# Two-layer forward pass: spatial gating, stick-breaking attention, mLSTM and MLPs

A Trainium2 kernel in Tile, and a series of changes to it. Each change is traced through the code, then its result is given.

The kernel runs 512 tokens of width 1024 through an even layer (spatial gating and stick-breaking attention), an MLP, an odd mLSTM layer and a second MLP. Most large products are three matmuls over high and low float32r parts, summed in PSUM by `mm3`; the attention scores take two, with both query parts stacked in `qs`; ScalarE, VectorE and GpSimd handle activations, norms and scans. Weights arrive in the order of `wall`, with the two `wv0` blocks put in at `V0`: `w_fetch` loads and splits each block into one of six `wh`/`wl` slots, and `w_take` hands blocks out in the same order. PSUM's eight banks are divided among tags `A` (2), `B` (3), `C` (2) and `O` (1), and `xhi`/`xlo` hold the transposed activations. Tile derives the ordering between engines from tile accesses and grants a slot once the earlier tile in it is released.

## The kernel

This version passes the check below.

~~~python
import itertools
from contextlib import ExitStack
import numpy as np
import concourse.bacc as bacc
import concourse.bass as bass
import concourse.tile as tile
from concourse import mybir
from concourse.bass_utils import run_bass_kernel_spmd
from concourse.masks import make_identity
F32 = mybir.dt.float32
F32R = mybir.dt.float32r
BF16 = mybir.dt.bfloat16
AF = mybir.ActivationFunctionType
ALU = mybir.AluOpType
AX = mybir.AxisListType
P = 128
T = 512
NT = 4
D = 1024
KT = 8
EPS = 1e-6
NEG = -1e30
PC = {}
_o = 0
for _n, _w in (("mixg0", 8), ("qng", 1), ("kng", 1),
               ("ong", 8), ("convw", 32), ("convb", 8), ("sgb", 8)):
    PC[_n] = (_o, _o + _w)
    _o += _w
PCOLS = _o
def _col(v):
    return np.ascontiguousarray(v.reshape(-1, P).T)
def prepare(i):
    f = lambda n: np.asarray(i[n])
    x = f("x")[0]
    hu = []
    def act_cols(w, c0, width):
        per = 1024 // width
        t = w[:, c0:c0 + width].reshape(KT // per, per, P, width)
        for a in range(KT // per):
            hu.append(t[a].transpose(1, 0, 2).reshape(P, 1024))
    def stat_cols(w, c0):
        hu.append(w[:, c0:c0 + P].reshape(KT, P, P).transpose(1, 0, 2).reshape(P, 1024))
    def rows(w):
        for a in range(w.shape[0] // P):
            hu.append(w[a * P:(a + 1) * P])
    def mlp(l):
        w1, w2 = f("mlp_w1")[l], f("mlp_w2")[l]
        for g in range(8):
            for ft in range(4):
                stat_cols(w1, (4 * g + ft) * P)
            rows(w2[g * 512:(g + 1) * 512])
    ew, ow = f("ev_w_in")[0], f("od_w_in")[0]
    for c0 in (512, 0, 1536, 1024, 2048):
        act_cols(ew, c0, 512)
    rows(f("ev_w_out")[0])
    mlp(0)
    for h in range(4):
        if h != 1:
            act_cols(ow, 1024 + 256 * max(h, 1), 256)
        act_cols(ow, 2048 + 256 * h, 256)
        stat_cols(ow, 128 * h)
        stat_cols(ow, 512 + 128 * h)
    rows(f("od_w_out")[0])
    mlp(1)
    par = np.zeros((P, PCOLS), np.float32)
    def put(n, a):
        par[:a.shape[0], PC[n][0]:PC[n][1]] = a
    put("mixg0", _col(f("mix_norm_g")[0]))
    put("qng", np.tile(f("sb_q_norm_g")[0], 2)[:, None])
    put("kng", np.tile(f("sb_k_norm_g")[0], 2)[:, None])
    put("ong", _col(f("od_out_norm_g")[0]))
    put("convw", f("od_conv_w")[0].reshape(4, 8, P).transpose(2, 1, 0).reshape(P, 32))
    put("convb", _col(f("od_conv_b")[0]))
    put("sgb", f("sg_b")[0].T)
    v0 = np.concatenate([ow[:, 1024:1280], ow[:, 3072:3080]], 1)
    v0 = v0.reshape(2, 4, P, 264).transpose(0, 2, 1, 3).reshape(2, P, 1056)
    gains = [f("mlp_norm_g")[0], f("mix_norm_g")[1], f("mlp_norm_g")[1]]
    grow = np.stack([np.broadcast_to(g, (P, D)) for g in gains])
    gbias = np.broadcast_to(np.concatenate([f("od_i_b")[0], f("od_f_b")[0]]), (P, 8))
    sgw = f("sg_w")[0].transpose(2, 0, 1).reshape(P, 8 * P)
    lngb = np.stack([np.broadcast_to(f("sg_ln_g")[0], (P, 512)), np.broadcast_to(f("sg_ln_b")[0], (P, 512))], 1)
    s = np.arange(P)
    cm = np.zeros((P, 3 * P), np.float32)
    cm[:, 0:P] = np.where(s[None, :] < s[:, None], 0.0, NEG)
    cm[:, P:2 * P] = np.where(s[None, :] >= s[:, None], 0.0, NEG)
    cm[:, 2 * P:3 * P] = (s[None, :] >= s[:, None])
    return {
        "x": np.ascontiguousarray(x.reshape(NT, P, D)),
        "xT": np.ascontiguousarray(x.T.reshape(KT, P, NT, P).transpose(2, 1, 0, 3)),
        "wall": np.stack(hu),
        "par": par, "wv0": np.ascontiguousarray(v0), "grow": np.ascontiguousarray(grow), "gbias": np.ascontiguousarray(gbias), "sgw": np.ascontiguousarray(sgw), "lngb": np.ascontiguousarray(lngb), "cm": cm,
    }
def program(tc, I, O, dbg=None):
    nc = tc.nc
    with ExitStack() as ctx:
        _program(ctx, tc, nc, I, O, dbg or {})
def _program(ctx, tc, nc, I, O, dbg):
    pool = lambda n, b=1: ctx.enter_context(tc.tile_pool(name=n, bufs=b))
    act, dve, pe, gp = nc.scalar, nc.vector, nc.tensor, nc.gpsimd
    f = lambda t: t.bitcast(F32)
    const = pool("const")
    wpool = pool("w")
    xpool = pool("x")
    st = pool("st", 2)
    ps = ctx.enter_context(tc.tile_pool(name="ps", bufs=1, space=bass.MemoryType.PSUM))
    NB = {"A": 2, "B": 3, "C": 2, "O": 1}
    cnt = [0]
    def bank(tag, dt=F32):
        cnt[0] += 1
        return ps.tile([P, 512], dt, name=f"ps{tag}{cnt[0]}", tag=f"ps{tag}", bufs=NB[tag])
    def sm(w, name, bufs=4):
        cnt[0] += 1
        return st.tile([P, w], F32, name=f"{name}{cnt[0]}", tag=name, bufs=bufs)
    wall = I["wall"]
    n_hu = wall.shape[0] + 2
    V0 = 20 + 8 + 64
    wq = []
    LA = 6
    def w_fetch():
        i = len(wq)
        if i < 4:
            raw = ld.tile([P, 1024], F32, name=f"wr{i}", tag="wr0", bufs=4)
        else:
            raw = wpool.tile([P, 1056], F32, name=f"wr{i}", tag="wr", bufs=2)
        hi = wpool.tile([P, 1056], F32R, name=f"wh{i}", tag="wh", bufs=6)
        lo = wpool.tile([P, 1056], F32R, name=f"wl{i}", tag="wl", bufs=6)
        n = 1056 if 0 <= i - V0 < 2 else 1024
        src = I["wv0"][i - V0] if n == 1056 else wall[i if i < V0 else i - 2]
        nc.sync.dma_start(out=raw[:, :n], in_=src)
        act.activation(hi[:, :n], raw[:, :n], AF.Copy)
        dve.tensor_tensor(lo[:, :n], raw[:, :n], f(hi[:, :n]), op=ALU.subtract)
        wq.append((hi, lo))
    wpos = [0]
    def w_take(n):
        a = wpos[0]
        wpos[0] += n
        while len(wq) < min(n_hu, wpos[0] + LA):
            w_fetch()
        return wq[a:a + n]
    par = const.tile([P, PCOLS], F32, name="par")
    nc.sync.dma_start(out=par, in_=I["par"])
    pc = lambda n, k=0, w=1: par[:, PC[n][0] + k:PC[n][0] + k + w]
    xhi = xpool.tile([P, KT, T], F32R, name="xhi")
    xlo = xpool.tile([P, KT, T], F32R, name="xlo")
    xs = [xpool.tile([P, D], F32, name=f"xres{t}") for t in range(NT)]
    r1 = [None] * NT
    r2 = [None] * NT
    er2 = [None] * NT
    def tts(t):
        return slice(t * P, (t + 1) * P)
    def stats(t, want):
        a = sm(2, "ssq")
        for hf in range(2):
            j = junk.tile([P, 512], F32, name=f"jk{cnt[0]}_{hf}", tag="jk", bufs=1)
            act.activation(j, xs[t][:, hf * 512:(hf + 1) * 512], AF.Square, accum_out=a[:, hf:hf + 1])
        ms = sm(1, "ms")
        dve.tensor_tensor(ms, a[:, 0:1], a[:, 1:2], op=ALU.add)
        me = sm(1, "me")
        dve.tensor_scalar(me, ms, 1.0 / D, EPS, op0=ALU.mult, op1=ALU.add)
        if want == "r2":
            r = sm(1, "r2")
            dve.reciprocal(r, me)
            r2[t] = r
        else:
            r = sm(1, "r1")
            gp.tensor_tensor(r, me, nhalf[:, 0:1], op=ALU.pow)
            r1[t] = r
            if want == "r1e":
                e = sm(1, "er2")
                dve.tensor_scalar(e, me, EPS, None, op0=ALU.mult)
                er2[t] = e
    def split_scaled(dhi, dlo, src, g):
        act.activation(dhi, src, AF.Copy, scale=g)
        dve.scalar_tensor_tensor(dlo, src, g, f(dhi), op0=ALU.mult, op1=ALU.subtract)
    def split(dhi, dlo, src):
        act.activation(dhi, src, AF.Copy)
        dve.tensor_tensor(dlo, src, f(dhi), op=ALU.subtract)
    def x_transpose(t, tr, gb):
        for q in range(2):
            c = slice(q * 512, (q + 1) * 512)
            xg = tr.tile([P, 512], F32, name=f"xg{cnt[0]}", tag="xg", bufs=2)
            gp.tensor_tensor(xg, xs[t][:, c], gb[:, c], op=ALU.mult)
            b = bank("B")
            for k in range(4):
                pe.transpose(b[:, k * P:(k + 1) * P], xg[:, k * P:(k + 1) * P], ident)
            split(xhi[:, 4 * q:4 * q + 4, tts(t)], xlo[:, 4 * q:4 * q + 4, tts(t)], b.rearrange("p (k t) -> p k t", k=4))
    def mm3(out, lh, ll, rh, rl, first, last):
        pe.matmul(out, lhsT=lh, rhs=rh, start=first, stop=False)
        pe.matmul(out, lhsT=lh, rhs=rl, start=False, stop=False)
        pe.matmul(out, lhsT=ll, rhs=rh, start=False, stop=last)
    junk = pool("junk")
    nhalf = const.tile([P, 8], F32, name="nhalf")
    dve.memset(nhalf, -0.5)
    warm = sm(8, "warm")
    act.activation(warm, nhalf, AF.Gelu_apprx_tanh)
    g3 = pc("mixg0", 0, KT).unsqueeze(2).to_broadcast([P, KT, P])
    with tc.tile_pool(name="ld", bufs=1) as ld:
        xr = []
        for t in range(NT):
            xr.append(ld.tile([P, KT, P], F32, name=f"xTr{t}"))
            nc.sync.dma_start(out=xr[t], in_=I["xT"][t])
            if t == 0:
                w_fetch()
                w_fetch()
                w_fetch()
                w_fetch()
            (dve if t == 0 else gp).tensor_tensor(xr[t], xr[t], g3, op=ALU.mult)
            split(xhi[:, :, tts(t)], xlo[:, :, tts(t)], xr[t])
        for t in range(NT):
            nc.sync.dma_start(out=xs[t], in_=I["x"][t])
            stats(t, "r1e")
    ident = const.tile([P, P], F32, name="ident")
    make_identity(nc, ident)
    identb = const.tile([P, P], BF16, name="identb")
    dve.tensor_copy(identb, ident)
    maskb = const.tile([P, P], BF16, name="maskb")
    tags = itertools.cycle("AAO")
    def act_chunk(hus, per, width, evac, tags=tags):
        for t in range(NT):
            b = bank(next(tags))
            for kt in range(KT):
                hi, lo = hus[kt // per]
                o = (kt % per) * width
                mm3(b[:, :width], xhi[:, kt, tts(t)], xlo[:, kt, tts(t)], hi[:, o:o + width], lo[:, o:o + width],
                    kt == 0, kt == KT - 1)
            evac(t, b[:, :width])
    def w_out(nk, hus, yh, yl):
        for t in range(NT):
            for hf in range(2):
                b = bank("A")
                for k in range(nk):
                    hi, lo = hus[k]
                    mm3(b, yh(k, t), yl(k, t), hi[:, hf * 512:(hf + 1) * 512], lo[:, hf * 512:(hf + 1) * 512],
                        k == 0, k == nk - 1)
                xv = xs[t][:, hf * 512:(hf + 1) * 512]
                dve.tensor_tensor(xv, b, xv, op=ALU.add)
            yield t
    def enter(gen, norm, want):
        with tc.tile_pool(name=f"tr{norm}", bufs=1) as tr:
            gb = tr.tile([P, D], F32, name=f"gb{norm}")
            nc.sync.dma_start(out=gb, in_=I["grow"][norm])
            def after(t):
                x_transpose(t, tr, gb)
                if want == "r1":
                    stats(t, want)
            for t in gen:
                if t:
                    after(t - 1)
            after(NT - 1)
        if want == "r2":
            for t in range(NT):
                stats(t, want)
    ev = ExitStack()
    epool = lambda n, b=1: ev.enter_context(tc.tile_pool(name=n, bufs=b))
    yap = epool("ya")
    yah = yap.tile([P, 4, T], F32R, name="yah")
    yal = yap.tile([P, 4, T], F32R, name="yal")
    with ExitStack() as gx:
        gpool = gx.enter_context(tc.tile_pool(name="gm", bufs=1))
        cm = gpool.tile([P, 3 * P], F32, name="cm")
        nc.sync.dma_start(out=cm, in_=I["cm"])
        dve.tensor_copy(maskb, cm[:, :P])
        lngb = gpool.tile([P, 2, 512], F32, name="lngb")
        nc.sync.dma_start(out=lngb, in_=I["lngb"])
        sgr = gpool.tile([P, 8 * P], F32, name="sgr")
        nc.sync.dma_start(out=sgr, in_=I["sgw"])
        sgh = gpool.tile([P, 8, P], F32R, name="sgh")
        sgl = gpool.tile([P, 8, P], F32R, name="sgl")
        s3 = sgr.rearrange("p (g t) -> p g t", g=8)
        dve.tensor_tensor(s3, s3, cm[:, 2 * P:].unsqueeze(1).to_broadcast([P, 8, P]), op=ALU.mult)
        split(sgh.rearrange("p g t -> p (g t)"), sgl.rearrange("p g t -> p (g t)"), sgr)
        vgh = gpool.tile([P, NT, 512], F32R, name="vgh")
        vgl = gpool.tile([P, NT, 512], F32R, name="vgl")
        mixed = gpool.tile([P, NT, 512], F32, name="mixed")
        def vg_evac(t, b):
            g = gpool.tile([P, 512], F32, name=f"vge{t}", tag="ge", bufs=3)
            act.activation(g, b, AF.Gelu_apprx_tanh, scale=r1[t])
            bs = sm(6, "bs")
            dve.bn_stats(bs, g)
            mv = sm(2, "mv")
            dve.bn_aggr(mv, bs)
            ve = sm(1, "ve")
            dve.tensor_scalar(ve, mv[:, 1:2], EPS, None, op0=ALU.add)
            rs = sm(1, "rs")
            gp.tensor_tensor(rs, ve, nhalf[:, 0:1], op=ALU.pow)
            dve.tensor_scalar(g, g, mv[:, 0:1], rs, op0=ALU.subtract, op1=ALU.mult)
            dve.tensor_tensor(g, g, lngb[:, 0, :], op=ALU.mult)
            dve.tensor_tensor(g, g, lngb[:, 1, :], op=ALU.add)
            split(vgh[:, t, :], vgl[:, t, :], g)
        act_chunk(w_take(4), 2, 512, vg_evac)
        def mixing():
            for gq in range(4):
                b = bank("B")
                for gi in range(2):
                    g = 2 * gq + gi
                    cs = slice(g * 64, (g + 1) * 64)
                    mm3(b[:, gi * 256:(gi + 1) * 256], sgh[:, g, :], sgl[:, g, :], vgh[:, :, cs], vgl[:, :, cs], True, True)
                for gi in range(2):
                    g = 2 * gq + gi
                    act.activation(mixed[:, :, g * 64:(g + 1) * 64],
                                   b[:, gi * 256:(gi + 1) * 256].rearrange("p (b c) -> p b c", b=NT),
                                   AF.Identity, bias=pc("sgb", g))
        def u_evac(t, b):
            g = gpool.tile([P, 512], F32, name=f"ue{t}", tag="ge", bufs=3)
            act.activation(g, b, AF.Gelu_apprx_tanh, scale=r1[t])
            if t == 0:
                mixing()
            dve.tensor_tensor(g, g, mixed[:, t, :], op=ALU.mult)
            c = bank("C")
            for k in range(4):
                pe.transpose(c[:, k * P:(k + 1) * P], g[:, k * P:(k + 1) * P], ident)
            split(yah[:, :, tts(t)], yal[:, :, tts(t)], c.rearrange("p (k t) -> p k t", k=4))
        act_chunk(w_take(4), 2, 512, u_evac)
    with ExitStack() as ax:
        ap = ax.enter_context(tc.tile_pool(name="at", bufs=1))
        qn = [ap.tile([P, 512], F32, name=f"qn{t}") for t in range(NT)]
        kn = [ap.tile([P, 1024], F32, name=f"kn{t}") for t in range(NT)]
        vh = ap.tile([P, NT, 512], F32R, name="vh")
        vl = ap.tile([P, NT, 512], F32R, name="vl")
        kng8 = ap.tile([P, 1], F32, name="kng8")
        dve.tensor_scalar(kng8, pc("kng"), 0.125, None, op0=ALU.mult)
        AO = (0, 512, 896, 1152)
        fl = lambda a: a[:, 0:3, :].rearrange("p k t -> p (k t)")
        ath = [fl(xhi), ap.tile([P, 1408], F32R, name="ath1")]
        atl = [fl(xlo), ap.tile([P, 1408], F32R, name="atl1")]
        def qk_evac(dst, dup):
            def ev_(t, b):
                j = junk.tile([P, 512], F32, name=f"sq{cnt[0]}", tag="jk", bufs=1)
                act.activation(j, b, AF.Square)
                ss = sm(8, "ss8")
                dve.tensor_reduce(ss, j.rearrange("p (h d) -> p h d", h=8), axis=AX.X, op=ALU.add)
                dve.tensor_scalar(ss, ss, 1.0 / 64, er2[t], op0=ALU.mult, op1=ALU.add)
                rs = sm(8, "rs8")
                gp.tensor_tensor(rs, ss, nhalf, op=ALU.pow)
                b3 = b.rearrange("p (h d) -> p h d", h=8)
                r3 = rs.unsqueeze(2).to_broadcast([P, 8, 64])
                if dup:
                    d4 = dst[t].rearrange("p (h e d) -> p h e d", h=8, e=2)
                    for e in range(2):
                        dve.tensor_tensor(d4[:, :, e, :], b3, r3, op=ALU.mult)
                else:
                    dve.tensor_tensor(dst[t].rearrange("p (h d) -> p h d", h=8), b3, r3, op=ALU.mult)
            return ev_
        act_chunk(w_take(4), 2, 512, qk_evac(kn, True))
        act_chunk(w_take(4), 2, 512, qk_evac(qn, False))
        def v_evac(t, b):
            split_scaled(vh[:, t, :], vl[:, t, :], b, r1[t])
        def tok_transpose(src, c0):
            c = bank("B")
            for t in range(NT):
                pe.transpose(c[:, tts(t)], src[t][:, c0:c0 + P], ident)
            return c
        qst = {}
        def head_scores(h):
            if h % 2 == 0:
                c = tok_transpose(qn, h * 64)
                for e in range(2):
                    es = slice(64 * e, 64 * e + 64)
                    qs = ap.tile([P, 512], F32R, name=f"qs{h + e}", tag="qs", bufs=3)
                    act.activation(qs[:64], c[es], AF.Copy, scale=pc("qng")[es])
                    dve.scalar_tensor_tensor(qs[64:], c[es], pc("qng")[es], f(qs[:64]), op0=ALU.mult, op1=ALU.subtract)
                    qst[h + e] = qs
            qs = qst[h]
            c = tok_transpose(kn, h * P)
            kh = ap.tile([P, 512], F32R, name=f"kh{h}", tag="kh", bufs=2)
            kl = ap.tile([P, 512], F32R, name=f"kl{h}", tag="kl", bufs=2)
            split_scaled(kh, kl, c, kng8)
            aa = [None] * NT
            z01 = None
            for tb in (3, 2, 1, 0):
                if tb > 1:
                    z = bank("B")
                else:
                    z01 = z01 if z01 is not None else bank("B")
                    z = z01[:, tb * 256:(tb + 1) * 256]
                n = P * (tb + 1)
                w = max(n, 256)
                pe.matmul(z[:, :w], lhsT=qs[:, tts(tb)], rhs=kh[:, :w], start=True, stop=False)
                pe.matmul(z[:, n - P:n], lhsT=identb, rhs=maskb[:, :P], start=False, stop=False)
                pe.matmul(z[:, :w], lhsT=qs[:, tts(tb)], rhs=kl[:, :w], start=False, stop=True)
                m = ap.tile([P, n], F32, name=f"m{h}_{tb}", tag=f"m{tb}", bufs=1)
                a = ap.tile([P, n], F32, name=f"a{h}_{tb}", tag=f"a{tb}", bufs=2)
                act.activation(m, z[:, :n], AF.Sigmoid, scale=-1.0)
                act.activation(a, z[:, :n], AF.Sigmoid)
                dve.tensor_tensor_scan(m[:, ::-1], m[:, ::-1], ones.to_broadcast([P, n]), 1.0,
                                       op0=ALU.mult, op1=ALU.mult)
                eng = dve if tb == 3 else gp
                eng.tensor_tensor(a[:, :n - 1], a[:, :n - 1], m[:, 1:n], op=ALU.mult)
                aa[tb] = a
            return aa
        ones = ap.tile([P, 1], F32, name="ones")
        gp.memset(ones, 1.0)
        def head_out(h, aa):
            hi, lo = ath[h % 2], atl[h % 2]
            for js in ((0,), (1,), (2, 3)):
                c = bank("C")
                n = 0
                for j in js:
                    for tb in range(j, NT):
                        pe.transpose(c[:, n:n + P], aa[tb][:, j * P:(j + 1) * P], ident)
                        n += P
                if len(js) == 1:
                    split(hi[:, AO[j]:AO[j] + n], lo[:, AO[j]:AO[j] + n], c[:, :n])
                else:
                    split(hi[:, 896:1152], lo[:, 896:1152], c[:, :256])
                    split(hi[:, 1280:1408], lo[:, 1280:1408], c[:, 256:384])
            o = bank("O")
            hs = slice(h * 64, (h + 1) * 64)
            for j in range(NT):
                t0 = min(j, 2) * P
                mm3(o[:64, t0:], vh[:, j, hs], vl[:, j, hs], hi[:, AO[j]:AO[j] + T - t0], lo[:, AO[j]:AO[j] + T - t0],
                    j == 0, j == NT - 1)
            pr = slice((h % 2) * 64, (h % 2) * 64 + 64)
            yh, yl = xhi[pr, 4 + h // 2, :], xlo[pr, 4 + h // 2, :]
            act.activation(yh, o[:64], AF.Copy)
            dve.tensor_tensor(yl, o[:64], f(yh), op=ALU.subtract)
        pend = head_scores(0)
        act_chunk(w_take(4), 2, 512, v_evac, itertools.cycle("A"))
        for a in ath + atl:
            gp.memset(f(a[:, 1152:1280]), 0.0)
        for h in range(8):
            cur, pend = pend, head_scores(h + 1) if h < 7 else None
            head_out(h, cur)
        for _ in w_out(4, w_take(4), lambda k, t: yah[:, k, tts(t)], lambda k, t: yal[:, k, tts(t)]):
            pass
    ev.close()
    enter(w_out(4, w_take(4), lambda k, t: xhi[:, 4 + k, tts(t)], lambda k, t: xlo[:, 4 + k, tts(t)]), 0, "r2")
    def mlp(last, nxt):
        with tc.tile_pool(name="mlp", bufs=1) as mp:
            for g in range(8):
                hs = []
                for ft in range(4):
                    (wh, wl), = w_take(1)
                    b = bank("AC"[ft % 2])
                    parts = ((0, 512),) if g or ft > 1 else ((0, 256), (256, 512))
                    for a0, a1 in parts:
                        for kt in range(KT):
                            cs = slice(kt * P, (kt + 1) * P)
                            mm3(b[:, a0:a1], wh[:, cs], wl[:, cs], xhi[:, kt, a0:a1], xlo[:, kt, a0:a1], kt == 0, kt == KT - 1)
                    r = mp.tile([P, T], F32, name=f"r{cnt[0]}", tag="r", bufs=2)
                    act.activation(r, b, AF.Relu)
                    s = mp.tile([P, T], F32, name=f"s{cnt[0]}", tag="s", bufs=2)
                    dve.scalar_tensor_tensor(s, b, 0.0, r, op0=ALU.max, op1=ALU.mult)
                    hh = mp.tile([P, T], F32R, name=f"hh{cnt[0]}", tag="hh", bufs=8)
                    hl = mp.tile([P, T], F32R, name=f"hl{cnt[0]}", tag="hl", bufs=8)
                    split(hh, hl, s)
                    hs.append((hh, hl))
                ws = w_take(4)
                def group(g=g, hs=hs, ws=ws):
                  for t in range(NT):
                    for hf in range(2):
                        b = bank("B")
                        c2 = slice(hf * 512, (hf + 1) * 512)
                        for ft in range(4):
                            mm3(b, hs[ft][0][:, tts(t)], hs[ft][1][:, tts(t)], ws[ft][0][:, c2], ws[ft][1][:, c2],
                                ft == 0, ft == 3)
                        xv = xs[t][:, c2]
                        dve.scalar_tensor_tensor(xv, b, r2[t], xv, op0=ALU.mult, op1=ALU.add)
                        if last and g == 7:
                            nc.sync.dma_start(out=O["out"][t][:, c2], in_=xv)
                    yield t
                if g == 7 and nxt:
                    enter(group(), *nxt)
                else:
                    for _ in group():
                        pass
    if dbg.get("stop") == "even":
        for t in range(NT):
            nc.sync.dma_start(out=O["out"][t], in_=xs[t])
        return
    vx = ExitStack()
    vpool = vx.enter_context(tc.tile_pool(name="vp", bufs=1))
    gpre = vpool.tile([P, NT, 8], F32, name="gpre")
    gbias = vpool.tile([P, 8], F32, name="gbias")
    nc.sync.dma_start(out=gbias, in_=I["gbias"])
    vch = {}
    def v_tiles(h):
        vhs = [vpool.tile([P, 258], F32R, name=f"vh{h}_{t}", tag=f"vh{t}", bufs=2) for t in range(NT)]
        vls = [vpool.tile([P, 258], F32R, name=f"vl{h}_{t}", tag=f"vl{t}", bufs=2) for t in range(NT)]
        for t in range(NT):
            gp.memset(f(vhs[t][:, 256:257]), 1.0)
            gp.memset(f(vhs[t][:, 257:258]), 0.0)
            gp.memset(f(vls[t][:, 256:258]), 0.0)
        vch[h] = (vhs, vls)
    v_tiles(0)
    mlp(False, (1, "r1"))
    if dbg.get("stop") == "mlp0":
        for t in range(NT):
            nc.sync.dma_start(out=O["out"][t], in_=xs[t])
        return
    with ExitStack() as ox:
        op_ = ox.enter_context(tc.tile_pool(name="od", bufs=1))
        dslot = lambda n, dt: op_.tile([P, 1280], dt, name=n, tag="dd", bufs=7)
        dd = [dslot(f"dd{h}", F32) for h in range(4)]
        yo = {}
        DO = (0, 512, 896, 1152)
        gcol = [op_.tile([P, 68], F32, name=f"gcol{t}") for t in range(NT)]
        emax = [op_.tile([P, 4], F32, name=f"emax{t}") for t in range(NT)]
        R1b = op_.tile([P, T], F32, name="R1b")
        onesq = op_.tile([P, 1], F32, name="onesq")
        gp.memset(onesq, 1.0)
        o3 = ox.enter_context(ExitStack())
        late = []
        def lp():
            if not late:
                late.append(o3.enter_context(tc.tile_pool(name="od3", bufs=1)))
            return late[0]
        def chunk256(hus, evac, width=256):
            act_chunk(hus, 4, width, evac)
        sog = {}
        def proj_v(h):
            if h:
                v_tiles(h)
            vhs, vls = vch[h]
            def evac(t, b):
                if h == 0:
                    dve.scalar_tensor_tensor(gpre[:, t, :], b[:, 256:], r1[t], gbias, op0=ALU.mult, op1=ALU.add)
                split_scaled(vhs[t][:, :256], vls[t][:, :256], b[:, :256], r1[t])
            chunk256(w_take(2), evac, 256 if h else 264)
        def proj_og(h):
            so = [op_.tile([P, 256], F32, name=f"so{h}_{t}", tag=f"so{t}", bufs=2) for t in range(NT)]
            sog[h] = so
            chunk256(w_take(2), lambda t, b: act.activation(so[t], b, AF.Sigmoid, scale=r1[t]))
        def gates():
            with tc.tile_pool(name="gate", bufs=1) as g_:
                maskt = g_.tile([P, P], F32, name="maskt")
                nc.sync.dma_start(out=maskt, in_=I["cm"][:, P:2 * P])
                rb = bank("B")
                for t in range(NT):
                    pe.transpose(rb[:, tts(t)], r1[t].to_broadcast([P, P]), ident)
                act.activation(R1b, rb, AF.Copy)
                pi, pf = bank("B"), bank("B")
                for t in range(NT):
                    pe.transpose(pi[:4, tts(t)], gpre[:, t, 0:4], ident)
                    pe.transpose(pf[:4, tts(t)], gpre[:, t, 4:8], ident)
                row = lambda n: g_.tile([4, T], F32, name=n)
                lf, t1, B, G = row("lf"), row("t1"), row("Bc"), g_.tile([68, T], F32, name="G")
                gp.memset(G, 0.0)
                act.activation(t1, pf[:4], AF.Abs)
                act.activation(t1, t1, AF.Exp, scale=-1.0)
                act.activation(t1, t1, AF.Ln, bias=1.0)
                dve.scalar_tensor_tensor(lf, pf[:4], 0.0, t1, op0=ALU.min, op1=ALU.subtract)
                dve.tensor_tensor_scan(B, onesr, lf, 0.0, op0=ALU.mult, op1=ALU.add)
                dve.tensor_tensor(G[0:4], pi[:4], B, op=ALU.subtract)
                dve.tensor_tensor_scan(t1, onesr, G[0:4], 0.0, op0=ALU.mult, op1=ALU.max)
                dve.scalar_tensor_tensor(G[32:36], B, -1.0, t1, op0=ALU.mult, op1=ALU.subtract)
                dve.tensor_scalar(G[64:68], t1, -1.0, None, op0=ALU.mult)
                for t in range(NT):
                    c = bank("C")
                    pe.transpose(c[:, :68], G[:, tts(t)], ident[:68, :68])
                    dve.tensor_copy(gcol[t], c[:, :68])
                    act.activation(emax[t], c[:, 32:36], AF.Exp)
                for h in range(4):
                    nb = bank("B")
                    for t in range(NT):
                        pe.transpose(nb[:, tts(t)], gcol[t][:, 64 + h:65 + h].to_broadcast([P, P]), ident)
                    for j in range(3):
                        act.activation(dd[h][:, DO[j] + P:DO[j] + T - j * P], nb[:, (j + 1) * P:], AF.Exp, bias=gcol[j][:, h:h + 1])
                    nd = g_.tile([P, NT, P], F32, name=f"nd{h}", tag="nd", bufs=2)
                    dve.tensor_tensor(nd, nb.rearrange("p (j t) -> p j t", j=NT),
                                      maskt.unsqueeze(1).to_broadcast([P, NT, P]), op=ALU.add)
                    for j in range(NT):
                        act.activation(dd[h][:, DO[j]:DO[j] + P], nd[:, j, :], AF.Exp, bias=gcol[j][:, h:h + 1])
        onesr = onesq[0:4, 0:1].to_broadcast([4, T])
        def proj_qk(h, which):
            (wh, wl), = w_take(1)
            ct = which * 4 + h
            b = bank(next(tags))
            for kt in range(KT):
                cs = slice(kt * P, (kt + 1) * P)
                mm3(b, wh[:, cs], wl[:, cs], xhi[:, kt, :], xlo[:, kt, :], kt == 0, kt == KT - 1)
            qc = lp().tile([P, T + 4], F32, name=f"qc{ct}", tag="qc", bufs=2)
            gp.memset(qc[:, 0:4], 0.0)
            dve.tensor_tensor(qc[:, 4:], b, R1b, op=ALU.mult)
            y = lp().tile([P, T], F32, name=f"cy{ct}", tag="cy", bufs=3)
            cw = lambda i: par[:, PC["convw"][0] + ct * 4 + i:PC["convw"][0] + ct * 4 + i + 1]
            dve.tensor_scalar(y, qc[:, 4:], cw(3), pc("convb", ct), op0=ALU.mult, op1=ALU.add)
            for i in range(3):
                dve.scalar_tensor_tensor(y, qc[:, 1 + i:1 + i + T], cw(i), y, op0=ALU.mult, op1=ALU.add)
            sg = qc[:, 4:]
            act.activation(sg, y, AF.Sigmoid)
            if which:
                dve.scalar_tensor_tensor(y, y, float(128 ** -0.5), sg, op0=ALU.mult, op1=ALU.mult)
            else:
                dve.tensor_tensor(y, y, sg, op=ALU.mult)
            hi = lp().tile([P, T], F32R, name=f"qkh{ct}", tag=f"qkh{which}", bufs=1)
            lo = lp().tile([P, T], F32R, name=f"qkl{ct}", tag=f"qkl{which}", bufs=1)
            split(hi, lo, y)
            return hi, lo
        SO = (0, 512, 896, 1152)
        def mlstm(h, q, k):
            sh = lp().tile([P, 1408], F32R, name=f"sh{h}", tag="sh", bufs=1)
            sl = lp().tile([P, 1408], F32R, name=f"sl{h}", tag="sl", bufs=1)
            for j in range(NT):
                t0 = min(j, 2) * P
                n = T - j * P
                z = bank("B")
                mm3(z[:, t0:], k[0][:, tts(j)], k[1][:, tts(j)], q[0][:, t0:], q[1][:, t0:], True, True)
                s = lp().tile([P, T], F32, name=f"sx{h}_{j}", tag="cy", bufs=3)
                dve.tensor_tensor(s[:, :n], z[:, j * P:], dd[h][:, DO[j]:DO[j] + n], op=ALU.mult)
                split(sh[:, SO[j]:SO[j] + n], sl[:, SO[j]:SO[j] + n], s[:, :n])
            vhs, vls = vch[h]
            if h < 3:
                yo[h] = [dslot(f"yo{h}{n}", F32R)[:, :2 * T].rearrange("p (e t) -> p e t", e=2) for n in "hl"]
            else:
                yo[h] = [xhi[:, 6:8], xlo[:, 6:8]]
            for t in range(NT):
                nm = bank("B")
                for j in range(t + 1):
                    cs = slice(SO[j] + (t - j) * P, SO[j] + (t - j + 1) * P)
                    mm3(nm[:, :258], sh[:, cs], sl[:, cs], vhs[j], vls[j], j == 0, j == t)
                jk = junk.tile([P, 512], F32, name=f"jq{h}_{t}", tag="jk", bufs=1)
                sq = sm(1, "nsq")
                act.activation(jk[:, :256], nm[:, :256], AF.Square, accum_out=sq)
                dn = sm(1, "dn")
                act.activation(dn, nm[:, 256:257], AF.Abs)
                dve.tensor_scalar(dn, dn, emax[t][:, h:h + 1], None, op0=ALU.max)
                d2 = sm(1, "d2")
                dve.scalar_tensor_tensor(d2, dn, EPS, dn, op0=ALU.mult, op1=ALU.mult)
                dve.scalar_tensor_tensor(d2, sq, 1.0 / 256, d2, op0=ALU.mult, op1=ALU.add)
                rs = sm(1, "nrs")
                gp.tensor_tensor(rs, d2, nhalf[:, 0:1], op=ALU.pow)
                y = lp().tile([P, 256], F32, name=f"yn{h}_{t}", tag="yn", bufs=2)
                dve.scalar_tensor_tensor(y, nm[:, :256], rs, sog[h][t], op0=ALU.mult, op1=ALU.mult)
                c = bank("C")
                for e in range(2):
                    pe.transpose(c[:, e * P:(e + 1) * P], y[:, e * P:(e + 1) * P], ident)
                for e in range(2):
                    kt = 2 * h + e
                    split_scaled(yo[h][0][:, e, tts(t)], yo[h][1][:, e, tts(t)], c[:, e * P:(e + 1) * P], pc("ong", kt))
        for h in range(4):
            if h == 0:
                proj_v(0)
                gates()
                proj_v(1)
            elif h > 1:
                proj_v(h)
            proj_og(h)
            q = proj_qk(h, 0)
            k = proj_qk(h, 1)
            mlstm(h, q, k)
        yv = lambda n, k0: lambda k, t: yo[(k0 + k) // 2][n][:, (k0 + k) % 2, tts(t)]
        for _ in w_out(4, w_take(4), yv(0, 0), yv(1, 0)):
            pass
        o3.close()
        enter(w_out(4, w_take(4), yv(0, 4), yv(1, 4)), 2, "r2")
    vx.close()
    if dbg.get("stop") == "odd":
        for t in range(NT):
            nc.sync.dma_start(out=O["out"][t], in_=xs[t])
        return
    mlp(True, None)
def kernel(**inputs):
    arrays = prepare(inputs)
    nc = bacc.Bacc("TRN2", target_bir_lowering=False, num_devices=1)
    ins = {n: nc.dram_tensor(n, a.shape, mybir.dt.from_np(a.dtype), kind="ExternalInput").ap() for n, a in arrays.items()}
    out = nc.dram_tensor("out", (NT, P, D), F32, kind="ExternalOutput").ap()
    with tile.TileContext(nc, schedule_with_timeline_sim=True) as tc:
        program(tc, ins, {"out": out})
    r = run_bass_kernel_spmd(nc, [arrays], core_ids=[0])
    return r.results[0]["out"].reshape(1, T, D)
~~~

## The check

Each version is built for the chip and then run in the instruction-level simulator with its race detector on. The run must end, and the outputs must be finite and agree with the reference within bounds. A version can fail by a data race (a PSUM bank conflict among them), a semaphore race, a deadlock, NaN or inf, wrong values, a read of memory that it has not written, or a refusal by the build. The simulator fills memory that was never written with NaN and refuses most reads of bytes that still belong to an earlier tile. Tile gives a tile its slot at its first write; tiles of one tag take their slots in the order in which the code first writes them, while other ready work may be reordered; a deadlock over slots is found when the kernel is built.

## Change 1, to the kernel above

~~~diff
--- before.py
+++ after.py
@@ -1,4 +1,3 @@
-import itertools
 from contextlib import ExitStack
 import numpy as np
 import concourse.bacc as bacc
@@ -55,8 +54,8 @@
     rows(f("ev_w_out")[0])
     mlp(0)
     for h in range(4):
-        if h != 1:
-            act_cols(ow, 1024 + 256 * max(h, 1), 256)
+        if h:
+            act_cols(ow, 1024 + 256 * h, 256)
         act_cols(ow, 2048 + 256 * h, 256)
         stat_cols(ow, 128 * h)
         stat_cols(ow, 512 + 128 * h)
@@ -213,11 +212,10 @@
     make_identity(nc, ident)
     identb = const.tile([P, P], BF16, name="identb")
     dve.tensor_copy(identb, ident)
-    maskb = const.tile([P, P], BF16, name="maskb")
-    tags = itertools.cycle("AAO")
-    def act_chunk(hus, per, width, evac, tags=tags):
+    maskb = const.tile([P, 2 * P], BF16, name="maskb")
+    def act_chunk(hus, per, width, evac):
         for t in range(NT):
-            b = bank(next(tags))
+            b = bank("A")
             for kt in range(KT):
                 hi, lo = hus[kt // per]
                 o = (kt % per) * width
@@ -259,7 +257,7 @@
         gpool = gx.enter_context(tc.tile_pool(name="gm", bufs=1))
         cm = gpool.tile([P, 3 * P], F32, name="cm")
         nc.sync.dma_start(out=cm, in_=I["cm"])
-        dve.tensor_copy(maskb, cm[:, :P])
+        dve.tensor_copy(maskb, cm[:, :2 * P])
         lngb = gpool.tile([P, 2, 512], F32, name="lngb")
         nc.sync.dma_start(out=lngb, in_=I["lngb"])
         sgr = gpool.tile([P, 8 * P], F32, name="sgr")
@@ -415,7 +413,7 @@
             act.activation(yh, o[:64], AF.Copy)
             dve.tensor_tensor(yl, o[:64], f(yh), op=ALU.subtract)
         pend = head_scores(0)
-        act_chunk(w_take(4), 2, 512, v_evac, itertools.cycle("A"))
+        act_chunk(w_take(4), 2, 512, v_evac)
         for a in ath + atl:
             gp.memset(f(a[:, 1152:1280]), 0.0)
         for h in range(8):
@@ -431,7 +429,7 @@
                 hs = []
                 for ft in range(4):
                     (wh, wl), = w_take(1)
-                    b = bank("AC"[ft % 2])
+                    b = bank("A")
                     parts = ((0, 512),) if g or ft > 1 else ((0, 256), (256, 512))
                     for a0, a1 in parts:
                         for kt in range(KT):
@@ -468,21 +466,6 @@
         for t in range(NT):
             nc.sync.dma_start(out=O["out"][t], in_=xs[t])
         return
-    vx = ExitStack()
-    vpool = vx.enter_context(tc.tile_pool(name="vp", bufs=1))
-    gpre = vpool.tile([P, NT, 8], F32, name="gpre")
-    gbias = vpool.tile([P, 8], F32, name="gbias")
-    nc.sync.dma_start(out=gbias, in_=I["gbias"])
-    vch = {}
-    def v_tiles(h):
-        vhs = [vpool.tile([P, 258], F32R, name=f"vh{h}_{t}", tag=f"vh{t}", bufs=2) for t in range(NT)]
-        vls = [vpool.tile([P, 258], F32R, name=f"vl{h}_{t}", tag=f"vl{t}", bufs=2) for t in range(NT)]
-        for t in range(NT):
-            gp.memset(f(vhs[t][:, 256:257]), 1.0)
-            gp.memset(f(vhs[t][:, 257:258]), 0.0)
-            gp.memset(f(vls[t][:, 256:258]), 0.0)
-        vch[h] = (vhs, vls)
-    v_tiles(0)
     mlp(False, (1, "r1"))
     if dbg.get("stop") == "mlp0":
         for t in range(NT):
@@ -499,6 +482,9 @@
         R1b = op_.tile([P, T], F32, name="R1b")
         onesq = op_.tile([P, 1], F32, name="onesq")
         gp.memset(onesq, 1.0)
+        gpre = op_.tile([P, NT, 8], F32, name="gpre")
+        gbias = op_.tile([P, 8], F32, name="gbias")
+        nc.sync.dma_start(out=gbias, in_=I["gbias"])
         o3 = ox.enter_context(ExitStack())
         late = []
         def lp():
@@ -507,12 +493,16 @@
             return late[0]
         def chunk256(hus, evac, width=256):
             act_chunk(hus, 4, width, evac)
+        vch = {}
         sog = {}
         def proj_v(h):
-            if h:
-                v_tiles(h)
-            vhs, vls = vch[h]
+            vhs = [op_.tile([P, 258], F32R, name=f"vh{h}_{t}", tag=f"vh{t}", bufs=2) for t in range(NT)]
+            vls = [op_.tile([P, 258], F32R, name=f"vl{h}_{t}", tag=f"vl{t}", bufs=2) for t in range(NT)]
+            vch[h] = (vhs, vls)
             def evac(t, b):
+                gp.memset(f(vhs[t][:, 256:257]), 1.0)
+                gp.memset(f(vhs[t][:, 257:258]), 0.0)
+                gp.memset(f(vls[t][:, 256:258]), 0.0)
                 if h == 0:
                     dve.scalar_tensor_tensor(gpre[:, t, :], b[:, 256:], r1[t], gbias, op0=ALU.mult, op1=ALU.add)
                 split_scaled(vhs[t][:, :256], vls[t][:, :256], b[:, :256], r1[t])
@@ -565,7 +555,7 @@
         def proj_qk(h, which):
             (wh, wl), = w_take(1)
             ct = which * 4 + h
-            b = bank(next(tags))
+            b = bank("A")
             for kt in range(KT):
                 cs = slice(kt * P, (kt + 1) * P)
                 mm3(b, wh[:, cs], wl[:, cs], xhi[:, kt, :], xlo[:, kt, :], kt == 0, kt == KT - 1)
@@ -629,12 +619,9 @@
                     kt = 2 * h + e
                     split_scaled(yo[h][0][:, e, tts(t)], yo[h][1][:, e, tts(t)], c[:, e * P:(e + 1) * P], pc("ong", kt))
         for h in range(4):
+            proj_v(h)
             if h == 0:
-                proj_v(0)
                 gates()
-                proj_v(1)
-            elif h > 1:
-                proj_v(h)
             proj_og(h)
             q = proj_qk(h, 0)
             k = proj_qk(h, 1)
@@ -644,7 +631,6 @@
             pass
         o3.close()
         enter(w_out(4, w_take(4), yv(0, 4), yv(1, 4)), 2, "r2")
-    vx.close()
     if dbg.get("stop") == "odd":
         for t in range(NT):
             nc.sync.dma_start(out=O["out"][t], in_=xs[t])
~~~

The change allocates the value tiles, `gpre` and `gbias` inside pool `od`, projects each head's values in its own iteration, reorders `wall` accordingly, widens `maskb`, and puts projection and MLP banks on tag `A`. Two things are to be checked: whether the `wall` order in `prepare` matches the `w_take` order, and whether columns 256:258 of every `vhs` and `vls` tile are written before `mlstm` reads them.

`V0` is 20 + 8 + 64 = 92, so `proj_v(0)` takes blocks 92 and 93, which `w_fetch` reads from `wv0`; later blocks come from `wall[i - 2]`. The calls then take 94–95 in `proj_og(0)`, 96 and 97 in `proj_qk`, and for each later head two for `proj_v(h)`, two for `proj_og(h)`, one and one. `prepare` under `if h:` appends no values for head 0, then og (2), q (1), k (1), and puts two value blocks first for heads 1 to 3. Block 94 is `wall[92]`, the first og block of head 0, so both sequences agree.

`evac(t, b)` runs for all four `t` of every head. Its three memsets write columns 256:258 of `vhs[t]` and `vls[t]`, and `split_scaled` writes 0:256. All 258 columns are therefore written by the head that owns the tile, also where head 2 takes the slot of head 0. `mlstm(h)` stands later in the same iteration, and Tile orders its matmuls after those writes. Head 0's reads precede head 2's first memset in the code, so two slots per tag suffice.

Verdict: it passes the check.

Result: the version passed the check.

## Change 2, to the kernel above

~~~diff
--- before.py
+++ after.py
@@ -499,6 +499,9 @@
         R1b = op_.tile([P, T], F32, name="R1b")
         onesq = op_.tile([P, 1], F32, name="onesq")
         gp.memset(onesq, 1.0)
+        gpre = op_.tile([P, NT, 8], F32, name="gpre")
+        gbias = op_.tile([P, 8], F32, name="gbias")
+        nc.sync.dma_start(out=gbias, in_=I["gbias"])
         o3 = ox.enter_context(ExitStack())
         late = []
         def lp():
@@ -507,12 +510,16 @@
             return late[0]
         def chunk256(hus, evac, width=256):
             act_chunk(hus, 4, width, evac)
+        vch = {}
         sog = {}
         def proj_v(h):
-            if h:
-                v_tiles(h)
-            vhs, vls = vch[h]
+            vhs = [op_.tile([P, 258], F32R, name=f"vh{h}_{t}", tag=f"vh{t}", bufs=2) for t in range(NT)]
+            vls = [op_.tile([P, 258], F32R, name=f"vl{h}_{t}", tag=f"vl{t}", bufs=2) for t in range(NT)]
+            vch[h] = (vhs, vls)
             def evac(t, b):
+                gp.memset(f(vhs[t][:, 256:257]), 1.0)
+                gp.memset(f(vhs[t][:, 257:258]), 0.0)
+                gp.memset(f(vls[t][:, 256:258]), 0.0)
                 if h == 0:
                     dve.scalar_tensor_tensor(gpre[:, t, :], b[:, 256:], r1[t], gbias, op0=ALU.mult, op1=ALU.add)
                 split_scaled(vhs[t][:, :256], vls[t][:, :256], b[:, :256], r1[t])
~~~

The change declares `gpre`, `gbias`, `vch` and the per-head value tiles in pool `od`, with their memsets in `evac`, and leaves pool `vp` and `v_tiles(0)` in place. Two things are to be checked: whether `vp`, `od` and `od3` fit in SBUF together with the pools already open, and whether `gates` and `mlstm` read the same `gpre` and `vch` tiles that `proj_v` writes.

When `lp()` opens `od3`, the pools `const`, `w`, `x`, `st`, `junk`, `vp` and `od` are open. Per partition and before padding, `w` holds 14 × 4224 = 59,136 bytes, `x` 49,152, `junk` 2,048 and `const` 1,320. `vp` has 16 slots of 1,032 bytes plus `gpre` and `gbias`: 16,672. `od` had 47,236 (35,840 of it in tag `dd`) and gains a second 16,672 for its own value tiles, `gpre` and `gbias`: 63,908. That is 192,236 before `st`.

`od3` needs 4,128 for `qc`, 6,144 for `cy`, 8,192 for the four q/k parts, 11,264 for `sh` and `sl`, and 2,048 for `yn`: 31,776. The total is 224,012 bytes, while the Trainium skill's SBUF page gives about 208 KiB usable, 212,992.

`gpre` and `vch` are rebound in `_program`, and `proj_v`, `gates` and `mlstm` all close over those names, so the data flow agrees. The tiles of `vp` then have no reader, yet `vx.close()` comes only after the `od` block, so `od3` cannot be placed.

Verdict: the build refuses it.

Result: the version was refused by the build.

~~~text
ValueError: Not enough space for pool "od3" with 31.0625 kb per partition, max_allocated=0 in MemoryType.SB. There was 17.0625 kb per partition left
  Pool allocated at kernel.py:509
  line 666, in kernel: program(tc, ins, {"out": out})
  line 95, in program: with ExitStack() as ctx:
~~~

## Change 3, to the kernel above

~~~diff
--- before.py
+++ after.py
@@ -315,8 +315,7 @@
         ap = ax.enter_context(tc.tile_pool(name="at", bufs=1))
         qn = [ap.tile([P, 512], F32, name=f"qn{t}") for t in range(NT)]
         kn = [ap.tile([P, 1024], F32, name=f"kn{t}") for t in range(NT)]
-        vh = ap.tile([P, NT, 512], F32R, name="vh")
-        vl = ap.tile([P, NT, 512], F32R, name="vl")
+        vc = ap.tile([P, NT, 8, 2, 64], F32R, name="vc")
         kng8 = ap.tile([P, 1], F32, name="kng8")
         dve.tensor_scalar(kng8, pc("kng"), 0.125, None, op0=ALU.mult)
         AO = (0, 512, 896, 1152)
@@ -344,7 +343,7 @@
         act_chunk(w_take(4), 2, 512, qk_evac(kn, True))
         act_chunk(w_take(4), 2, 512, qk_evac(qn, False))
         def v_evac(t, b):
-            split_scaled(vh[:, t, :], vl[:, t, :], b, r1[t])
+            split_scaled(vc[:, t, :, 0, :], vc[:, t, :, 1, :], b.rearrange("p (h d) -> p h d", h=8), r1[t])
         def tok_transpose(src, c0):
             c = bank("B")
             for t in range(NT):
@@ -405,22 +404,27 @@
                     split(hi[:, 896:1152], lo[:, 896:1152], c[:, :256])
                     split(hi[:, 1280:1408], lo[:, 1280:1408], c[:, 256:384])
             o = bank("O")
-            hs = slice(h * 64, (h + 1) * 64)
             for j in range(NT):
                 t0 = min(j, 2) * P
-                mm3(o[:64, t0:], vh[:, j, hs], vl[:, j, hs], hi[:, AO[j]:AO[j] + T - t0], lo[:, AO[j]:AO[j] + T - t0],
-                    j == 0, j == NT - 1)
+                v2 = vc[:, j, h].rearrange("p e d -> p (e d)")
+                for i, w in enumerate((hi, lo)):
+                    pe.matmul(o[:, t0:], lhsT=v2, rhs=w[:, AO[j]:AO[j] + T - t0], start=j == 0 and i == 0,
+                              stop=j == NT - 1 and i == 1)
             pr = slice((h % 2) * 64, (h % 2) * 64 + 64)
             yh, yl = xhi[pr, 4 + h // 2, :], xlo[pr, 4 + h // 2, :]
-            act.activation(yh, o[:64], AF.Copy)
-            dve.tensor_tensor(yl, o[:64], f(yh), op=ALU.subtract)
-        pend = head_scores(0)
+            ot = junk.tile([P, T], F32, name=f"ot{h}", tag="jk", bufs=1)[pr]
+            act.activation(ot, o[64:], AF.Copy)
+            dve.tensor_tensor(ot, o[:64], ot, op=ALU.add)
+            act.activation(yh, ot, AF.Copy)
+            gp.tensor_tensor(yl, ot, f(yh), op=ALU.subtract)
+        pend = [head_scores(0), head_scores(1)]
         act_chunk(w_take(4), 2, 512, v_evac, itertools.cycle("A"))
         for a in ath + atl:
             gp.memset(f(a[:, 1152:1280]), 0.0)
         for h in range(8):
-            cur, pend = pend, head_scores(h + 1) if h < 7 else None
-            head_out(h, cur)
+            if 2 <= h + 1 < 8:
+                pend.append(head_scores(h + 1))
+            head_out(h, pend.pop(0))
         for _ in w_out(4, w_take(4), lambda k, t: yah[:, k, tts(t)], lambda k, t: yal[:, k, tts(t)]):
             pass
     ev.close()
@@ -455,9 +459,12 @@
                             mm3(b, hs[ft][0][:, tts(t)], hs[ft][1][:, tts(t)], ws[ft][0][:, c2], ws[ft][1][:, c2],
                                 ft == 0, ft == 3)
                         xv = xs[t][:, c2]
-                        dve.scalar_tensor_tensor(xv, b, r2[t], xv, op0=ALU.mult, op1=ALU.add)
-                        if last and g == 7:
-                            nc.sync.dma_start(out=O["out"][t][:, c2], in_=xv)
+                        nq = 2 if last and g == 7 and t == NT - 1 else 1
+                        for e in range(nq):
+                            cq = slice(e * 512 // nq, (e + 1) * 512 // nq)
+                            dve.scalar_tensor_tensor(xv[:, cq], b[:, cq], r2[t], xv[:, cq], op0=ALU.mult, op1=ALU.add)
+                            if last and g == 7:
+                                nc.sync.dma_start(out=O["out"][t][:, hf * 512 + cq.start:hf * 512 + cq.stop], in_=xv[:, cq])
                     yield t
                 if g == 7 and nxt:
                     enter(group(), *nxt)
~~~

The change packs value high and low parts into `vc`, sums both halves of `o` through `ot`, computes scores for two heads before the value projection, and splits the last output stores. Two things are to be checked: whether two slots per `a` tag suffice for the heads held in `pend`, and whether `o[64:]` and `o[:64]` hold matching low and high contributions that reach the partitions `pr`.

`head_scores(0)` and `head_scores(1)` fill both slots of tags `a0` to `a3`. At h = 0 the test `2 <= h + 1 < 8` is false, so `head_out(0)` pops head 0, and its ten transposes are the last readers of those tiles. At h = 1 `head_scores(2)` first writes new `a` tiles in slots whose readers all stand earlier in the code; then head 1 is popped. The pattern repeats through head 7, so `pend` never holds more than two heads and two slots suffice.

`v2` is 128 columns: 64 high values, then 64 low. Multiplying it by `hi` and by `lo` gives o[:64] = Vh·(hi+lo) and o[64:] = Vl·(hi+lo). Only the first of eight matmuls has `start`, and with t0 = 0 it covers all 512 columns. ScalarE copies `o[64:]` into `ot`, already sliced to `pr`; VectorE adds `o[:64]`, its only PSUM input; `yh` and `yl` are written on the same `pr`, and GpSimd touches SBUF only. The last stores cover 0:256 and 256:512 of each half.

Verdict: it passes the check.

Result: the version passed the check.

## Change 4, on top of change 3

~~~diff
--- before.py
+++ after.py
@@ -116,6 +116,8 @@
     V0 = 20 + 8 + 64
     wq = []
     LA = 6
+    LAV = 4
+    RATE = 0.2
     def w_fetch():
         i = len(wq)
         if i < 4:
@@ -128,13 +130,13 @@
         src = I["wv0"][i - V0] if n == 1056 else wall[i if i < V0 else i - 2]
         nc.sync.dma_start(out=raw[:, :n], in_=src)
         act.activation(hi[:, :n], raw[:, :n], AF.Copy)
-        dve.tensor_tensor(lo[:, :n], raw[:, :n], f(hi[:, :n]), op=ALU.subtract)
+        (gp if i in range(14,30) else dve).tensor_tensor(lo[:, :n], raw[:, :n], f(hi[:, :n]), op=ALU.subtract)
         wq.append((hi, lo))
     wpos = [0]
-    def w_take(n):
+    def w_take(n, la=LA):
         a = wpos[0]
         wpos[0] += n
-        while len(wq) < min(n_hu, wpos[0] + LA):
+        while len(wq) < min(n_hu, wpos[0] + la):
             w_fetch()
         return wq[a:a + n]
     par = const.tile([P, PCOLS], F32, name="par")
@@ -195,17 +197,20 @@
     act.activation(warm, nhalf, AF.Gelu_apprx_tanh)
     g3 = pc("mixg0", 0, KT).unsqueeze(2).to_broadcast([P, KT, P])
     with tc.tile_pool(name="ld", bufs=1) as ld:
-        xr = []
-        for t in range(NT):
-            xr.append(ld.tile([P, KT, P], F32, name=f"xTr{t}"))
-            nc.sync.dma_start(out=xr[t], in_=I["xT"][t])
-            if t == 0:
-                w_fetch()
-                w_fetch()
-                w_fetch()
-                w_fetch()
-            (dve if t == 0 else gp).tensor_tensor(xr[t], xr[t], g3, op=ALU.mult)
-            split(xhi[:, :, tts(t)], xlo[:, :, tts(t)], xr[t])
+        xr = [ld.tile([P, KT, P], F32, name=f"xTr{t}") for t in range(NT)]
+        def x_load(t, k0, k1, eng):
+            v = xr[t][:, k0:k1]
+            nc.sync.dma_start(out=v, in_=I["xT"][t][:, k0:k1])
+            eng.tensor_tensor(v, v, g3[:, k0:k1], op=ALU.mult)
+            split(xhi[:, k0:k1, tts(t)], xlo[:, k0:k1, tts(t)], v)
+        x_load(0, 0, 2, dve)
+        w_fetch()
+        x_load(0, 2, KT, dve)
+        w_fetch()
+        w_fetch()
+        w_fetch()
+        for t in range(1, NT):
+            x_load(t, 0, KT, gp)
         for t in range(NT):
             nc.sync.dma_start(out=xs[t], in_=I["x"][t])
             stats(t, "r1e")
@@ -347,9 +352,18 @@
         def tok_transpose(src, c0):
             c = bank("B")
             for t in range(NT):
-                pe.transpose(c[:, tts(t)], src[t][:, c0:c0 + P], ident)
+                i = pe.transpose(c[:, tts(t)], src[t][:, c0:c0 + P], ident)
+            step(i)
             return c
         qst = {}
+        fill = []
+        acc = [0.0]
+        def step(ins):
+            acc[0] += RATE if fill else 0
+            if acc[0] >= 1:
+                acc[0] -= 1
+                with tc.issue_after(ins.ins):
+                    next(fill[0], None)
         def head_scores(h):
             if h % 2 == 0:
                 c = tok_transpose(qn, h * 64)
@@ -376,7 +390,7 @@
                 w = max(n, 256)
                 pe.matmul(z[:, :w], lhsT=qs[:, tts(tb)], rhs=kh[:, :w], start=True, stop=False)
                 pe.matmul(z[:, n - P:n], lhsT=identb, rhs=maskb[:, :P], start=False, stop=False)
-                pe.matmul(z[:, :w], lhsT=qs[:, tts(tb)], rhs=kl[:, :w], start=False, stop=True)
+                step(pe.matmul(z[:, :w], lhsT=qs[:, tts(tb)], rhs=kl[:, :w], start=False, stop=True))
                 m = ap.tile([P, n], F32, name=f"m{h}_{tb}", tag=f"m{tb}", bufs=1)
                 a = ap.tile([P, n], F32, name=f"a{h}_{tb}", tag=f"a{tb}", bufs=2)
                 act.activation(m, z[:, :n], AF.Sigmoid, scale=-1.0)
@@ -396,8 +410,9 @@
                 n = 0
                 for j in js:
                     for tb in range(j, NT):
-                        pe.transpose(c[:, n:n + P], aa[tb][:, j * P:(j + 1) * P], ident)
+                        i = pe.transpose(c[:, n:n + P], aa[tb][:, j * P:(j + 1) * P], ident)
                         n += P
+                step(i)
                 if len(js) == 1:
                     split(hi[:, AO[j]:AO[j] + n], lo[:, AO[j]:AO[j] + n], c[:, :n])
                 else:
@@ -408,8 +423,9 @@
                 t0 = min(j, 2) * P
                 v2 = vc[:, j, h].rearrange("p e d -> p (e d)")
                 for i, w in enumerate((hi, lo)):
-                    pe.matmul(o[:, t0:], lhsT=v2, rhs=w[:, AO[j]:AO[j] + T - t0], start=j == 0 and i == 0,
-                              stop=j == NT - 1 and i == 1)
+                    x_ = pe.matmul(o[:, t0:], lhsT=v2, rhs=w[:, AO[j]:AO[j] + T - t0], start=j == 0 and i == 0,
+                                   stop=j == NT - 1 and i == 1)
+                step(x_)
             pr = slice((h % 2) * 64, (h % 2) * 64 + 64)
             yh, yl = xhi[pr, 4 + h // 2, :], xlo[pr, 4 + h // 2, :]
             ot = junk.tile([P, T], F32, name=f"ot{h}", tag="jk", bufs=1)[pr]
@@ -417,15 +433,28 @@
             dve.tensor_tensor(ot, o[:64], ot, op=ALU.add)
             act.activation(yh, ot, AF.Copy)
             gp.tensor_tensor(yl, ot, f(yh), op=ALU.subtract)
+        def w_out_pieces(hus):
+            for t in range(NT):
+                for hf in range(2):
+                    c2 = slice(hf * 512, (hf + 1) * 512)
+                    for k in range(4):
+                        if k == 0:
+                            b = bank("A")
+                        mm3(b, yah[:, k, tts(t)], yal[:, k, tts(t)], hus[k][0][:, c2], hus[k][1][:, c2], k == 0, k == 3)
+                        if k == 3:
+                            xv = xs[t][:, c2]
+                            dve.tensor_tensor(xv, b, xv, op=ALU.add)
+                        yield
         pend = [head_scores(0), head_scores(1)]
-        act_chunk(w_take(4), 2, 512, v_evac, itertools.cycle("A"))
-        for a in ath + atl:
-            gp.memset(f(a[:, 1152:1280]), 0.0)
+        act_chunk(w_take(4, LAV), 2, 512, v_evac, itertools.cycle("A"))
+        pieces = w_out_pieces(w_take(4, 0))
+        fill[:] = [pieces]
         for h in range(8):
             if 2 <= h + 1 < 8:
                 pend.append(head_scores(h + 1))
             head_out(h, pend.pop(0))
-        for _ in w_out(4, w_take(4), lambda k, t: yah[:, k, tts(t)], lambda k, t: yal[:, k, tts(t)]):
+        fill.clear()
+        for _ in pieces:
             pass
     ev.close()
     enter(w_out(4, w_take(4), lambda k, t: xhi[:, 4 + k, tts(t)], lambda k, t: xlo[:, 4 + k, tts(t)]), 0, "r2")
~~~

The change loads the first `xT` block in two parts, moves some weight subtractions to GpSimd, interleaves `w_out_pieces` with attention through `step`, and drops the memset over `ath` and `atl`. Two things are to be checked: whether columns 1152:1280 of `ath` and `atl` hold zeros when `head_out` reads them, and whether the `issue_after` edges and `wh`/`wl` slots leave an order that can complete.

`head_out` writes `hi` and `lo` at 0:512, 512:896, 896:1152 and 1280:1408. For j = 3, t0 is 256 and `AO[3]` is 1152, so the matmuls read `w[:, 1152:1408]`. The deleted `gp.memset` was the only writer that put zeros in 1152:1280. Head 0 uses views of `xhi` and `xlo`, where those columns are kt = 2, tokens 128:256: written data, so nothing is refused, but it adds nonzero products into `o[:, 256:384]`.

Head 1 uses `ath1` and `atl1`, tiles of pool `at`, opened after `gm` closed. No instruction writes columns 1152:1280 of `ath1`; the bytes there still belong to an earlier `gm` tile, and the j = 3 read is refused. That stops the run before head 0's wrong sums can be compared. A chip would also sum stale data.

Each `issue_after` edge runs from an earlier traced TensorE instruction to a later one, so no circle forms. Weights 20–23 serve the pieces; 22 and 23 reuse slots of 16 and 17, released by the value projection.

Verdict: it reads memory that it has not written, or goes out of bounds.

Result: the version read memory that it had not written, or went out of bounds.

~~~text
RuntimeError: Attempt to read data for sbuf tensor ath1_635 (id: 136) accessed memory that's potentially conflicting with
  - ue1_540 (line 309, 
~~~

## Change 5, on top of change 3

~~~diff
--- before.py
+++ after.py
@@ -195,17 +195,20 @@
     act.activation(warm, nhalf, AF.Gelu_apprx_tanh)
     g3 = pc("mixg0", 0, KT).unsqueeze(2).to_broadcast([P, KT, P])
     with tc.tile_pool(name="ld", bufs=1) as ld:
-        xr = []
-        for t in range(NT):
-            xr.append(ld.tile([P, KT, P], F32, name=f"xTr{t}"))
-            nc.sync.dma_start(out=xr[t], in_=I["xT"][t])
-            if t == 0:
-                w_fetch()
-                w_fetch()
-                w_fetch()
-                w_fetch()
-            (dve if t == 0 else gp).tensor_tensor(xr[t], xr[t], g3, op=ALU.mult)
-            split(xhi[:, :, tts(t)], xlo[:, :, tts(t)], xr[t])
+        xr = [ld.tile([P, KT, P], F32, name=f"xTr{t}") for t in range(NT)]
+        def x_load(t, k0, k1, eng):
+            v = xr[t][:, k0:k1]
+            nc.sync.dma_start(out=v, in_=I["xT"][t][:, k0:k1])
+            eng.tensor_tensor(v, v, g3[:, k0:k1], op=ALU.mult)
+            split(xhi[:, k0:k1, tts(t)], xlo[:, k0:k1, tts(t)], v)
+        x_load(0, 0, 2, dve)
+        w_fetch()
+        x_load(0, 2, KT, dve)
+        w_fetch()
+        w_fetch()
+        w_fetch()
+        for t in range(1, NT):
+            x_load(t, 0, KT, gp)
         for t in range(NT):
             nc.sync.dma_start(out=xs[t], in_=I["x"][t])
             stats(t, "r1e")
@@ -459,12 +462,9 @@
                             mm3(b, hs[ft][0][:, tts(t)], hs[ft][1][:, tts(t)], ws[ft][0][:, c2], ws[ft][1][:, c2],
                                 ft == 0, ft == 3)
                         xv = xs[t][:, c2]
-                        nq = 2 if last and g == 7 and t == NT - 1 else 1
-                        for e in range(nq):
-                            cq = slice(e * 512 // nq, (e + 1) * 512 // nq)
-                            dve.scalar_tensor_tensor(xv[:, cq], b[:, cq], r2[t], xv[:, cq], op0=ALU.mult, op1=ALU.add)
-                            if last and g == 7:
-                                nc.sync.dma_start(out=O["out"][t][:, hf * 512 + cq.start:hf * 512 + cq.stop], in_=xv[:, cq])
+                        dve.scalar_tensor_tensor(xv, b, r2[t], xv, op0=ALU.mult, op1=ALU.add)
+                        if last and g == 7:
+                            nc.sync.dma_start(out=O["out"][t][:, c2], in_=xv)
                     yield t
                 if g == 7 and nxt:
                     enter(group(), *nxt)
~~~

The change loads the first `xT` block in two parts through `x_load`, spreads the first weight fetches around them, and restores one final update and store per 512 columns. Two things are to be checked: whether the `x_load` calls fill all of `xhi` and `xlo` with correctly matched slices of `g3`, and whether the first four `w_fetch` calls keep their order in `wq` and their `wr0` slots.

`x_load(0, 0, 2, dve)` and `x_load(0, 2, KT, dve)` cover k = 0..1 and 2..7 of token block 0; the loop covers k = 0..7 of blocks 1 to 3. That is 2 + 6 + 24 = 32 blocks, each of the 8 × 4 once. Inside, `v`, `I["xT"][t][:, k0:k1]`, `g3[:, k0:k1]` and the `xhi`/`xlo` targets share the same k range, and `tts(t)` matches `t`. Tile orders DMA, multiply and `split` through `v`, and `par`, behind `g3`, is loaded earlier. Every column of `xhi` and `xlo` is filled with the right gain.

`w_fetch` takes `i = len(wq)`, so its four calls get 0, 1, 2, 3 and append in that order whatever stands between them. Four raw tiles use four `wr0` slots, and four of six `wh`/`wl` slots, so nothing is reused. All four calls lie inside the `ld` block; the next fetch has i = 4 and uses `wpool`.

At the end, each 512-column `xv` is updated once, and its DMA reads it after that write; 4 × 2 stores cover the output.

Verdict: it passes the check.

Result: the version passed the check.

## Change 6, on top of change 3

~~~diff
--- before.py
+++ after.py
@@ -116,6 +116,8 @@
     V0 = 20 + 8 + 64
     wq = []
     LA = 6
+    LAV = 4
+    RATE = 0.2
     def w_fetch():
         i = len(wq)
         if i < 4:
@@ -128,13 +130,13 @@
         src = I["wv0"][i - V0] if n == 1056 else wall[i if i < V0 else i - 2]
         nc.sync.dma_start(out=raw[:, :n], in_=src)
         act.activation(hi[:, :n], raw[:, :n], AF.Copy)
-        dve.tensor_tensor(lo[:, :n], raw[:, :n], f(hi[:, :n]), op=ALU.subtract)
+        (gp if i in range(14, 30) else dve).tensor_tensor(lo[:, :n], raw[:, :n], f(hi[:, :n]), op=ALU.subtract)
         wq.append((hi, lo))
     wpos = [0]
-    def w_take(n):
+    def w_take(n, la=LA):
         a = wpos[0]
         wpos[0] += n
-        while len(wq) < min(n_hu, wpos[0] + LA):
+        while len(wq) < min(n_hu, wpos[0] + la):
             w_fetch()
         return wq[a:a + n]
     par = const.tile([P, PCOLS], F32, name="par")
@@ -347,9 +349,18 @@
         def tok_transpose(src, c0):
             c = bank("B")
             for t in range(NT):
-                pe.transpose(c[:, tts(t)], src[t][:, c0:c0 + P], ident)
+                i = pe.transpose(c[:, tts(t)], src[t][:, c0:c0 + P], ident)
+            step(i)
             return c
         qst = {}
+        fill = []
+        acc = [0.0]
+        def step(ins):
+            acc[0] += RATE if fill else 0
+            if acc[0] >= 1:
+                acc[0] -= 1
+                with tc.issue_after(ins.ins):
+                    next(fill[0], None)
         def head_scores(h):
             if h % 2 == 0:
                 c = tok_transpose(qn, h * 64)
@@ -376,7 +387,7 @@
                 w = max(n, 256)
                 pe.matmul(z[:, :w], lhsT=qs[:, tts(tb)], rhs=kh[:, :w], start=True, stop=False)
                 pe.matmul(z[:, n - P:n], lhsT=identb, rhs=maskb[:, :P], start=False, stop=False)
-                pe.matmul(z[:, :w], lhsT=qs[:, tts(tb)], rhs=kl[:, :w], start=False, stop=True)
+                step(pe.matmul(z[:, :w], lhsT=qs[:, tts(tb)], rhs=kl[:, :w], start=False, stop=True))
                 m = ap.tile([P, n], F32, name=f"m{h}_{tb}", tag=f"m{tb}", bufs=1)
                 a = ap.tile([P, n], F32, name=f"a{h}_{tb}", tag=f"a{tb}", bufs=2)
                 act.activation(m, z[:, :n], AF.Sigmoid, scale=-1.0)
@@ -396,8 +407,9 @@
                 n = 0
                 for j in js:
                     for tb in range(j, NT):
-                        pe.transpose(c[:, n:n + P], aa[tb][:, j * P:(j + 1) * P], ident)
+                        i = pe.transpose(c[:, n:n + P], aa[tb][:, j * P:(j + 1) * P], ident)
                         n += P
+                step(i)
                 if len(js) == 1:
                     split(hi[:, AO[j]:AO[j] + n], lo[:, AO[j]:AO[j] + n], c[:, :n])
                 else:
@@ -408,8 +420,9 @@
                 t0 = min(j, 2) * P
                 v2 = vc[:, j, h].rearrange("p e d -> p (e d)")
                 for i, w in enumerate((hi, lo)):
-                    pe.matmul(o[:, t0:], lhsT=v2, rhs=w[:, AO[j]:AO[j] + T - t0], start=j == 0 and i == 0,
-                              stop=j == NT - 1 and i == 1)
+                    x_ = pe.matmul(o[:, t0:], lhsT=v2, rhs=w[:, AO[j]:AO[j] + T - t0], start=j == 0 and i == 0,
+                                   stop=j == NT - 1 and i == 1)
+                step(x_)
             pr = slice((h % 2) * 64, (h % 2) * 64 + 64)
             yh, yl = xhi[pr, 4 + h // 2, :], xlo[pr, 4 + h // 2, :]
             ot = junk.tile([P, T], F32, name=f"ot{h}", tag="jk", bufs=1)[pr]
@@ -417,15 +430,30 @@
             dve.tensor_tensor(ot, o[:64], ot, op=ALU.add)
             act.activation(yh, ot, AF.Copy)
             gp.tensor_tensor(yl, ot, f(yh), op=ALU.subtract)
+        def w_out_pieces(hus):
+            for t in range(NT):
+                for hf in range(2):
+                    c2 = slice(hf * 512, (hf + 1) * 512)
+                    for k in range(4):
+                        if k == 0:
+                            b = bank("A")
+                        mm3(b, yah[:, k, tts(t)], yal[:, k, tts(t)], hus[k][0][:, c2], hus[k][1][:, c2], k == 0, k == 3)
+                        if k == 3:
+                            xv = xs[t][:, c2]
+                            dve.tensor_tensor(xv, b, xv, op=ALU.add)
+                        yield
         pend = [head_scores(0), head_scores(1)]
-        act_chunk(w_take(4), 2, 512, v_evac, itertools.cycle("A"))
+        act_chunk(w_take(4, LAV), 2, 512, v_evac, itertools.cycle("A"))
+        pieces = w_out_pieces(w_take(4, 0))
+        fill[:] = [pieces]
         for a in ath + atl:
             gp.memset(f(a[:, 1152:1280]), 0.0)
         for h in range(8):
             if 2 <= h + 1 < 8:
                 pend.append(head_scores(h + 1))
             head_out(h, pend.pop(0))
-        for _ in w_out(4, w_take(4), lambda k, t: yah[:, k, tts(t)], lambda k, t: yal[:, k, tts(t)]):
+        fill.clear()
+        for _ in pieces:
             pass
     ev.close()
     enter(w_out(4, w_take(4), lambda k, t: xhi[:, 4 + k, tts(t)], lambda k, t: xlo[:, 4 + k, tts(t)]), 0, "r2")
~~~

The change moves some weight subtractions to GpSimd, varies the `w_take` lookahead, and issues the first output projection in pieces between attention instructions through `step`, keeping the `ath`/`atl` memset. Two things are to be checked: whether the `issue_after` edges and the `wh`/`wl` slots leave an order that can complete, and whether each tag `A` accumulation in `w_out_pieces` survives intact across the interleaved matmuls until its evacuation.

Fetches reach block 21 at the q projection (16 + `LA` − 1). `w_take(4, LAV)` adds 22 and 23, which reuse the slots of 16 and 17; the value projection reads those and needs only 16–19. `w_take(4, 0)` fetches nothing, so 20–23 stay for the pieces. Block 24 is first fetched after the pieces are drained. Each `issue_after` edge leads from an earlier traced TensorE instruction to a later matmul, so edges and slots close no circle.

After `fill` is set, `step` runs 8 × 7 times in `head_out` and 33 times in `head_scores`: 89 calls, every fifth issuing a piece, 17 in all. `for _ in pieces` issues the other 15 of 32 inside pool `at`, before `ev.close()` releases `yah`. In the loop only pieces use tag `A`; scores and transposes use `B` and `C`, outputs `O`. The Trainium skill's PSUM page says a `first_mm` clears bits only in its own bank, so an open sum survives between pieces. `b` persists across yields, k = 0 starts it, k = 3 evacuates it, and two banks alternate.

Verdict: it passes the check.

Result: the version passed the check.
